# Transformer block with windowed attention, squared-ReLU feed-forward and RMS norms

A Trainium2 kernel in Tile, and a series of changes to it. Each change is traced through the code, then its result is given.

Each operand of the projection and feed-forward matmuls is split into a high and a low float32r part, and `mm3` adds three products of those parts in PSUM. Windowed attention runs as units whose score, transpose and apply steps are interleaved with projection work from `Filler`. The first feed-forward layer, for each of the NQ = 8 column blocks, forms seven products whose left operands `X[p]` and right operands `wops` are half blocks or signed sums of them, and adds them into four outputs through `kept` tiles. A squared ReLU follows, and `put` stores the result to DRAM for the second layer, which `product2` computes in PSUM chains "a", "b" and "c". Tagged pools ("pg" 35, "ws" 3, "pg2" 10, "ab" 3, "tp" 2) reuse their slots, and tracked tile dependencies order the engines.

## The inputs

The reference program's inputs, by name, type and shape:

~~~text
x: float32 [1, 1024, 1024]
norm1_g: float32 [1, 1024]
w_in: float32 [1, 1024, 2304]
sinks_a: float32 [1, 8]
rel_bias_b: float32 [1, 8, 257]
out_norm_a_g: float32 [1, 512]
out_norm_b_g: float32 [1, 512]
w_out: float32 [1, 1024, 1024]
norm2_g: float32 [1, 1024]
w_ff1: float32 [1, 1024, 4096]
w_ff2: float32 [1, 4096, 1024]
final_norm_g: float32 [1024]
~~~

## The kernel

This version passes the check below. Parts that the changes do not touch are left out, as marked.

~~~python
from contextlib import ExitStack
import concourse.bass as bass
import concourse.tile as tile
from concourse import mybir
from concourse._compat import with_exitstack
from concourse.masks import make_identity
F32 = mybir.dt.float32
F32R = mybir.dt.float32r
AF = mybir.ActivationFunctionType
ALU = mybir.AluOpType
PSUM = bass.MemoryType.PSUM
DRAM = bass.MemoryType.DRAM
P = 128
SEQ = 1024
D = 1024
NK = D // P
TB = SEQ // P
HALF = 512
DFF = 4096
NQ = DFF // (4 * P)
HD = 64
EPS = 1e-6
NEG = -1e30
BIG = 3e38
QA0, KA0, VA0, QB0, KB0, VB0 = 0, 512, 640, 768, 1280, 1792
NPAGES = 35
GQ = 2
AHEAD1 = 2
AT_ONCE = 3
AHEAD2 = 2
LOAD2 = 3
LOOK_AHEAD = 2
START_FILL = 3
A_FILL = 7
B_FILL = (11, 14)
LAST_FILL = ((12, 9), (12, 10))
NEXT_AT = {(4, 2): (1, 2), (6, 4): (1, 1, 2, 2), (10, 4): (1, 3, 4, 7)}
POOL_NORM = ((1, 0), (1, 1))
# ... lines 39 to 56 left out
):
    nc = tc.nc
    cp = ctx.enter_context(tc.tile_pool(name="cp", bufs=1))
    main = ctx.enter_context(tc.tile_pool(name="main", bufs=1))
    cv = ctx.enter_context(tc.tile_pool(name="cv", bufs=1))
    small = ctx.enter_context(tc.tile_pool(name="small", bufs=4))
    dp = ctx.enter_context(tc.tile_pool(name="dp", bufs=1, space=DRAM))
    def f(ap):
        return ap.bitcast(F32)
    def page(shape, name, dt=F32R):
        return main.tile(shape, dt, tag="pg", bufs=NPAGES, name=name)
    def stage(shape, name, dt=F32):
        return main.tile(shape, dt, tag="ws", bufs=3, name=name)
    ident = cp.tile([P, P], F32, name="ident")
    make_identity(nc, ident)
    ones = cv.tile([P, 1], F32, name="ones")
    nc.vector.memset(ones, 1.0)
    eps4 = cv.tile([P, 1], F32, name="eps4")
    nc.vector.memset(eps4, EPS / 4)
    nsink = cv.tile([P, 8], F32, name="nsink")
    psink = cv.tile([P, 8], F32, name="psink")
    ogc = cv.tile([P, 8], F32, name="ogc")
    g1c = cv.tile([P, 8], F32, name="g1c")
    nc.scalar.dma_start(g1c, norm1_g)
    warm = cv.tile([P, 1], F32, name="warm")
    nc.scalar.activation(warm, eps4, AF.Sqrt)
    small.tile([P, 120], F32, tag="pad", bufs=1, name="pad")
    last_load = [None]
    def load(dst, src, mark=False):
        ins = nc.sync.dma_start(dst, src)
        if last_load[0] is not None:
            dep = mybir.DependencyInfo(mybir.DependencyClass.NoSync, mybir.DependencyReason.DATA)
            tc.add_manual_dep(ins.ins, last_load[0], dep, reason="program order")
        if mark:
            last_load[0] = ins.ins.name
    pe_order = {"on": False, "last": None}
    def pe(ins):
        if pe_order["on"]:
            if pe_order["last"] is not None:
                dep = mybir.DependencyInfo(mybir.DependencyClass.NoSync, mybir.DependencyReason.DATA)
                tc.add_manual_dep(ins.ins, pe_order["last"], dep, reason="program order")
            pe_order["last"] = ins.ins.name
    def matmul(*args, **kw):
        pe(nc.tensor.matmul(*args, **kw))
    def transpose(*args):
        pe(nc.tensor.transpose(*args))
    def split_l(engine, lo, full, hi):
        engine.tensor_tensor(lo, full, f(hi), ALU.subtract)
    def rstd(ss, n, width, name, r=None):
        if r is None:
            r = small.tile([P, width], F32, tag=f"rs{width}", name=f"r_{name}")
        u = small.tile([P, width], F32, tag=f"ru{width}", bufs=2, name=f"u_{name}")
        w = small.tile([P, width], F32, tag=f"rw{width}", bufs=2, name=f"w_{name}")
        q = small.tile([P, width], F32, tag=f"rq{width}", bufs=2, name=f"q_{name}")
        nc.scalar.activation(u, ss, AF.Sqrt, bias=eps4, scale=1.0 / (4 * n))
        nc.vector.tensor_scalar(w, ss, 1.0 / (4 * n), EPS / 4, ALU.mult, ALU.add)
        nc.vector.reciprocal(q, u)
        if width == 1:
            nc.vector.tensor_scalar(w, w, q, u, ALU.mult, ALU.add)
        else:
            nc.vector.tensor_tensor(w, w, q, ALU.mult)
            nc.vector.tensor_tensor(w, w, u, ALU.add)
        nc.vector.reciprocal(r, w)
        return r
    def mm3(ps, a, b, start, stop, shared=False):
        matmul(ps, a[0], b[0], start=start, stop=False, skip_group_check=shared)
        matmul(ps, a[0], b[1], start=False, stop=False, skip_group_check=shared)
        matmul(ps, a[1], b[0], start=False, stop=stop, skip_group_check=shared)
    def load_weight(src, shape, name, low_engine, cuts=1, pieces=1):
        st = stage(shape, f"st_{name}")
        w = [page(shape, f"w{hl}_{name}") for hl in range(2)]
        def steps():
            n = shape[1] // cuts
            for i in range(0, shape[1], n):
                load(st[:, i : i + n], src[:, i : i + n])
                for j in range(i, i + n, n // pieces):
                    c = slice(j, j + n // pieces)
                    nc.scalar.activation(w[0][:, c], st[:, c], AF.Copy)
                    split_l(low_engine, w[1][:, c], st[:, c], w[0][:, c])
                yield
# ... lines 137 to 141 left out
    def dram(shape, name):
        return dp.tile(shape, F32, tag=name, name=name)
# ... lines 144 to 148 left out
    sp = sp_.enter_context(tc.tile_pool(name="sp", bufs=1))
    sps = sp_.enter_context(tc.tile_pool(name="sps", bufs=1, space=PSUM))
    r1 = cv.tile([P, TB], F32, name="r1")
# ... lines 152 to 155 left out
    def load_xT(t, k):
        if k % 2 == 0:
            xs[t] = sp.tile([P, 2, HALF], F32, tag="xs", bufs=6, name=f"xs{t}{k // 2}")
        src = xs[t][:, k % 2]
        nc.sync.dma_start(src, xT_src[:, k, t * HALF : (t + 1) * HALF])
        gain = g1c[:, k : k + 1]
        hi, lo = (nT[t][hl][k // 2][:, k % 2] for hl in range(2))
        nc.scalar.activation(hi, src, AF.Copy, scale=gain)
        nc.vector.scalar_tensor_tensor(lo, src, gain, f(hi), ALU.mult, ALU.subtract)
    def token_scales(t):
        ss = small.tile([P, 4], F32, tag="ss4", name=f"ss1_{t}")
        for b in range(4):
            tb = 4 * t + b
            xr = sp.tile([P, D], F32, tag="xr", bufs=4, name=f"xr{tb}")
            load(xr, x[tb * P : (tb + 1) * P, :], True)
            nc.scalar.activation(xr, xr, AF.Square, accum_out=ss[:, b : b + 1])
        rstd(ss, D, 4, f"n1_{t}", r1[:, 4 * t : 4 * t + 4])
    def scales_along(t):
        tp = sps.tile([P, HALF], F32, tag="r", bufs=2, name=f"r1_{t}")
        for b in range(4):
            transpose(tp[:, b * P : (b + 1) * P], r1[:, 4 * t + b : 4 * t + b + 1].to_broadcast([P, P]), ident)
        nc.scalar.activation(R1[:, t * HALF : (t + 1) * HALF], tp, AF.Copy)
    def project(acc, w, t, ks=range(NK)):
        for k in ks:
            n = [nT[t][hl][k // 2][:, k % 2, :] for hl in range(2)]
            mm3(acc, (w[0][:, k], w[1][:, k]), n, k == 0, k == NK - 1)
    def place(acc, kind, name, dst, t, low_engine):
        if name == "vA":
            st = page([P, 2, HALF], f"ts_{name}_{t}")
        else:
            st = main.tile([P, 2, HALF], F32R, tag="tst", bufs=2, name=f"ts_{name}_{t}")
# ... lines 187 to 204 left out
    def turn_v(st, name, dst, t, psum, tag, bufs):
        tp = psum.tile([P, 4, 2, HD], F32, tag=tag, bufs=bufs, name=f"vt_{name}_{t}")
        for b in range(4):
            transpose(tp[:, b].rearrange("p a c -> p (a c)"), f(st[:, 0, b * P : (b + 1) * P]), ident)
        hi = dst[t][:, :, :, :HD]
        nc.scalar.activation(hi, tp, AF.Copy)
        split_l(nc.vector, dst[t][:, :, :, HD:], tp, hi)
    def proj_weight(c0, name, low_engine, *cuts):
        return load_weight(w_in[:, c0 : c0 + P].rearrange("(k p) c -> p k c", p=P), [P, NK, P], name, low_engine, *cuts)
    def new_q(name):
        return [page([P, SEQ], f"Q{name}{s}") for s in range(2)]
    def new_k(name):
        return [page([P, SEQ], f"K{name}{s}") for s in range(4)]
    def new_v(name):
        return [page([P, 4, 2, 2 * HD], f"V{name}{t}") for t in range(2)]
    def in_proj(c0, kind, name, dst, new):
# ... lines 221 to 223 left out
        for t in range(2):
            acc = aps.tile([P, HALF], F32, tag="w", bufs=3, name=f"ip_{name}_{t}")
# ... lines 226 to 239 left out
    KA, VA, Q = new_k("A"), new_v("A"), new_q("A0")
    first = [("k", KA0, "kA", KA), ("q", QA0, "qA0", Q), ("v", VA0, "vA", VA)]
    def load_steps(plan):
        for work in plan:
            if isinstance(work, int):
                load_xT(0, work)
            else:
                next(work)
# ... lines 248 to 258 left out
    def first_acc(n, t):
        return sps.tile([P, HALF], F32, tag=f"ip{n}{t}", bufs=1, name=f"ip_{first[n][2]}_{t}")
    def first_place(n, t, acc):
        kind, _, name, dst = first[n]
        return place(acc, kind, name, dst, t, nc.vector)
# ... lines 264 to 284 left out
    aps = ap_.enter_context(tc.tile_pool(name="aps", bufs=1, space=PSUM, reuse_waits="tile"))
    at = ap_.enter_context(tc.tile_pool(name="at", bufs=1, reuse_waits="tile"))
    padF = [at.tile([P, 2, 2 * P], F32R, name=f"padF{i}") for i in range(1)]
    padL = [at.tile([P, 2, 2 * P], F32R, name=f"padL{i}") for i in range(2)]
# ... lines 289 to 293 left out
    def window(kind, i):
        nb = min(i, 1 if kind == "A" else 4) + 1
        return i - nb + 1, nb * P
# ... lines 297 to 309 left out
    def exponentials(kind, i, bias, init, S, pr, nm, sm):
        k0, n = window(kind, i)
        w = (2 if kind == "A" else 5) * P
        bs = bias[:, w - n : w]
        if n > 512:
            v = lambda a: a.rearrange("p (a b) -> p a b", a=2)
            nc.vector.tensor_tensor_reduce(v(pr[:, :n]), S[:, :, :320], v(bs), -1.0, init, ALU.add, ALU.min, nm)
        else:
            nc.vector.tensor_tensor_reduce(pr[:, :n], S[:, 0, :n], bs, -1.0, init, ALU.add, ALU.min, nm)
        nc.scalar.activation(pr[:, :n], pr[:, :n], AF.Exp, bias=nm, scale=-1.0, accum_out=sm)
        return k0, n, pr
    def stats(name):
        return [small.tile([P, 4], F32, tag=t, name=f"{t}_{name}") for t in ("nm", "sm", "rc")]
    def split_transposed(tp, T, lo, hi):
        nc.scalar.activation(T[:, 0, lo:hi], tp, AF.Copy)
        split_l(nc.vector, T[:, 1, lo:hi], tp, T[:, 0, lo:hi])
    sq = {}
    class Pair:
        def __init__(self, kind, j, Q, K, V, y=None):
            self.kind, self.j, self.Q, self.K, self.V, self.y = kind, j, Q, K, V, y
            self.m = j if kind == "A" else 4 + j
            self.bias, self.out = [], {}
        def biases(self):
            if self.bias:
                return self.bias
            for s in range(2):
                h = 2 * self.j + s
                b = at.tile([P, 5 * P], F32, tag="bias", bufs=2, name=f"b_{self.kind}{h}")
# ... lines 338 to 347 left out
        def rows(self, t):
            if t not in self.out:
                self.out[t] = (
                    at.tile([P, HALF], F32, tag="Y", bufs=2, name=f"Y{self.m}_{t}"),
                    at.tile([P, HALF], F32, tag="yc", bufs=1, name=f"yc{self.m}_{t}"),
                )
            return self.out[t]
        def finish(self, t):
            Y, yc = self.out[t]
            c = slice(t * HALF, (t + 1) * HALF)
            if self.j == 0 and t == 0:
                sq[self.kind] = page([P, SEQ], f"sq{self.kind}", F32)
            acc = sq[self.kind][:, c]
            if self.j == 0:
                nc.gpsimd.tensor_tensor(acc, Y, Y, ALU.mult)
            elif self.m == 7 and t == 1:
                nc.scalar.activation(yc, Y, AF.Square)
                nc.vector.tensor_tensor(acc, acc, yc, ALU.add)
            else:
                y2 = page([P, HALF], f"y2{t}_{self.m}", F32)
                nc.gpsimd.tensor_tensor(y2, Y, Y, ALU.mult)
                nc.gpsimd.tensor_tensor(acc, acc, y2, ALU.add)
            if self.y is None:
                y = page([P, 2, HALF], f"y{t}_{self.m}")
                split_y(y, Y, self.m)
                nc.sync.dma_start(yd[self.m, :, t], f(y))
            else:
                split_y(self.y[t], Y, self.m)
    class UnitA:
        def __init__(self, pair, i0):
            self.pair, self.i0, self.name = pair, i0, f"A{pair.j}_{i0}"
            self.first = [lambda s=s: self.score(s) for s in range(2)]
            self.second = [lambda: self.turn(0), lambda: self.turn(1), lambda: self.apply(0), lambda: self.apply(1)]
            self.P = {}
            self.T = {}
            self.banks = [[x for x in ((i0 - 1, (0,)), (i0 + 1, (1,))) if x[0] >= 0], [(i0, (0, 1))]]
        def score(self, s):
            p, j = self.pair, self.pair.j
            if s == 0:
                self.nm, self.sm, self.rc = stats(self.name)
                self.S = aps.tile([P, 2, 2, 2 * P], F32, tag="S", bufs=2, name=f"S_{self.name}")
            pt = at.tile([P, 5 * P], F32, tag="P", bufs=6, name=f"P_{self.name}_{s}")
# ... lines 390 to 401 left out
            for s in range(2):
                c = slice(2 * s, 2 * s + 2)
                nc.scalar.activation(es[:, c], self.nm[:, c], AF.Exp, bias=psink[:, 2 * j + s : 2 * j + s + 1])
            nc.vector.tensor_tensor(self.sm, self.sm, es, ALU.add)
            nc.vector.reciprocal(self.rc, self.sm)
            for (b, s), (k0, n, q) in self.P.items():
                engine = nc.gpsimd if (b, s) in POOL_NORM else nc.vector
                engine.tensor_scalar(q[:, :n], q[:, :n], self.rc[:, 2 * s + b : 2 * s + b + 1], None, ALU.mult)
        def turn(self, u):
            tp = aps.tile([P, HALF], F32, tag="w", bufs=3, name=f"pt_{self.name}_{u}")
            T = self.T[u] = at.tile([P, 2, HALF], F32R, tag="PT", bufs=3, name=f"T_{self.name}_{u}")
            col = 0
            for kb, qs in self.banks[u]:
                for b in qs:
                    for s in range(2):
                        k0, _, q = self.P[b, s]
                        transpose(tp[:, col : col + P], q[:, (kb - k0) * P : (kb - k0 + 1) * P], ident)
                        col += P
            split_transposed(tp[:, :col], T, 0, col)
        def apply(self, u):
            p = self.pair
            if u == 0:
                self.av = aps.tile([P, 2, 2, P], F32, tag="av", bufs=1, name=f"av_{self.name}")
            av = self.av.rearrange("p a b c -> p (a b c)")
            col = 0
            for n, (kb, qs) in enumerate(self.banks[u]):
                w = 2 * P * len(qs)
                for hl in range(2):
                    matmul(
                        av[:, qs[0] * 2 * P : qs[0] * 2 * P + w], p.V[kb // 4][:, kb % 4, p.j // 2],
                        self.T[u][:, hl, col : col + w],
                        start=u == 0 and n == 0 and hl == 0, stop=u == 1 and hl == 1, skip_group_check=True,
                    )
                col += w
# ... lines 436 to 438 left out
            c = slice(self.i0 % 4 * P, (self.i0 % 4 + 2) * P)
            v = lambda a: a.rearrange("p (a b) -> p a b", a=2)
            for s in range(2):
                row = slice(s * HD, (s + 1) * HD)
                nc.scalar.activation(v(yc[row, c]), self.av[HD:, :, s, :], AF.Copy)
                nc.vector.tensor_tensor(v(ym[row, c]), self.av[:HD, :, s, :], v(yc[row, c]), ALU.add)
            if self.i0 % 4 == 2:
                p.finish(self.i0 // 4)
    class UnitB:
        def __init__(self, pair, s, t):
            self.pair, self.s, self.t, self.h = pair, s, t, 2 * pair.j + s
            self.i0, self.name = 4 * t, f"B{self.h}_{t}"
            self.kbs = list(range(max(0, self.i0 - 4), self.i0 + 4))
            self.first = [lambda b=b: self.score(b) for b in range(4)]
            self.second = [lambda n=n: self.step(n) for n in range(len(self.kbs) + 2)]
            self.P = {}
            self.T = {}
        def score(self, b):
# ... lines 457 to 460 left out
            S = aps.tile([P, 2, 512], F32, tag="S", bufs=2, name=f"S_{self.name}_{b}")
            pt = at.tile([P, 5 * P], F32, tag="P", bufs=6, name=f"P_{self.name}_{b}")
# ... lines 463 to 468 left out
        def step(self, n):
            if n < len(self.kbs):
                self.turn(self.kbs[n])
            if n > 1:
                self.apply(self.kbs[n - 2])
        def span(self, kb):
            return range(max(kb, self.i0), min(kb + 4, self.i0 + 3) + 1)
        def turn(self, kb):
            qs = self.span(kb)
            w = len(qs) * P
            tp = aps.tile([P, HALF], F32, tag="w", bufs=3, name=f"pt_{self.name}_{kb}")
            for n, i in enumerate(qs):
                k0, _, q = self.P[i]
                transpose(tp[:, n * P : (n + 1) * P], q[:, (kb - k0) * P : (kb - k0 + 1) * P], ident)
            c0 = (qs[0] - self.i0) * P
            if w == P:
                front = c0 == 0
                pads = padF if front else padL
                T = pads[pad_count[front] % len(pads)]
                pad_count[front] += 1
                lo = 0 if front else P
                c0 -= lo
                split_transposed(tp[:, :w], T, lo, lo + P)
                w = 2 * P
            else:
                T = at.tile([P, 2, HALF], F32R, tag="PT", bufs=3, name=f"T_{self.name}_{kb}")
                split_transposed(tp[:, :w], T, 0, w)
            self.T[kb] = (T, c0, w)
        def apply(self, kb):
            p = self.pair
            first, last = kb == self.kbs[0], kb == self.kbs[-1]
            if first:
                self.av = aps.tile([P, HALF], F32, tag="av", bufs=1, name=f"av_{self.name}")
            T, c0, w = self.T[kb]
            for hl in range(2):
                matmul(
                    self.av[:, c0 : c0 + w], p.V[kb // 4][:, kb % 4, self.s], T[:, hl, :w],
                    start=first and hl == 0, stop=last and hl == 1, skip_group_check=True,
                )
            if not last:
# ... lines 509 to 513 left out
            if self.s:
                engine = nc.vector if p.m == 7 and self.t == 1 else nc.gpsimd
                engine.tensor_tensor(ym, ym, yc, ALU.add)
                p.finish(self.t)
    def split_y(y, src, m):
        gain = ogc[:, m : m + 1]
        nc.scalar.activation(y[:, 0], src, AF.Copy, scale=gain)
        nc.vector.scalar_tensor_tensor(y[:, 1], src, gain, f(y[:, 0]), ALU.mult, ALU.subtract)
    def new_y(m):
        return [page([P, 2, HALF], f"y{t}_{m}") for t in range(2)]
    def group_rstd(kind, psum, tag, bufs, r):
        ps = psum.tile([P, TB], F32, tag=tag, bufs=bufs, name=f"ss_{kind}")
        for tb in range(TB):
            matmul(ps[:, tb : tb + 1], sq[kind][:, tb * P : (tb + 1) * P], ones, start=True, stop=True)
        return rstd(ps, HALF, TB, f"g{kind}", r)
    nc.vector.tensor_scalar(nsink, psink, -1.0, None, ALU.mult)
    def load_y(m):
        y = new_y(m)
        for t in range(2):
            nc.sync.dma_start(f(y[t]), yd[m, :, t])
        return y
    def out_weight(m):
        return load_weight(w_out[m * P : (m + 1) * P, :], [P, D], f"o{m}", pool, 1, 2)
    hres = {}
    def out_proj_step(ps, ys, ws, q, tb, c):
        y = ys[q][tb // 4][:, :, tb % 4 * P : (tb % 4 + 1) * P]
        mm3(ps, (y[:, 0], y[:, 1]), [v[:, c] for v in ws[q]], q == 0, q == 3)
    class Filler:
        def __init__(self):
            self.queue = []
            self.due = 0.0
        def add(self, name, work, started=False):
            self.queue.append([name, work, started])
        def ready(self, n):
            for item in self.queue[:n]:
                if not item[2]:
                    next(item[1])
                    item[2] = True
        def step(self):
            while self.queue:
                self.ready(2)
                try:
                    next(self.queue[0][1])
                    return
                except StopIteration:
                    self.queue.pop(0)
        def steps(self, n):
            self.due += n
            while self.due >= 1:
                self.due -= 1
                self.step()
        def finish(self, name):
            while any(q[0] == name for q in self.queue):
                self.step()
    def interleave(unit, nexts, n_fill):
        rows = len(unit.second)
        at_row = NEXT_AT.get((rows, len(nexts)), [n * rows // len(nexts) for n in range(len(nexts))])
        done = 0
        for r, work in enumerate(unit.second):
            work()
            while done < len(nexts) and at_row[done] <= r:
                nexts[done]()
                done += 1
            fill.steps(n_fill / rows)
    def out_proj_a():
        ys, ws = [], []
# ... lines 580 to 583 left out
        for tb in range(TB):
            h = hres[tb] = page([P, D], f"h{tb}", F32)
            nc.sync.dma_start(h, x[tb * P : (tb + 1) * P, :])
            for dh in range(2):
                c = slice(dh * HALF, (dh + 1) * HALF)
                ps = aps.tile([P, HALF], F32, tag="w", bufs=3, name=f"op_A_{tb}_{dh}")
                for q in range(4):
                    out_proj_step(ps, ys, ws, q, tb, c)
                    if q == 3:
                        nc.vector.scalar_tensor_tensor(h[:, c], ps, rA[:, tb : tb + 1], h[:, c], ALU.mult, ALU.add)
                    yield
    fill = Filler()
    units = []
    fill.add("A1", ahead_A1, True)
    for j in range(4):
        if j > 1:
            fill.add(f"A{j}", in_proj(QA0 + j * P, "q", f"qA{j}", Qs[j], new_q))
        pair = Pair("A", j, Qs[j], KA, VA)
        units += [(UnitA(pair, i0), f"A{j}", A_FILL) for i0 in range(0, TB, 2)]
    y7 = new_y(7)
    for j in range(4):
        Q, K, V = [], [], []
        fill.add(f"B{j}", in_proj(KB0 + j * P, "k", f"kB{j}", K, new_k))
        fill.add(f"B{j}", in_proj(QB0 + j * P, "q", f"qB{j}", Q, new_q))
        fill.add(f"B{j}", in_proj(VB0 + j * P, "v", f"vB{j}", V, new_v))
        pair = Pair("B", j, Q, K, V, y7 if j == 3 else None)
        units += [(UnitB(pair, s, t), f"B{j}", B_FILL[t] if j < 3 else LAST_FILL[t][s]) for t in range(2) for s in range(2)]
    fill.add("out", out_proj_a())
    ahead = []
    def look_ahead(n):
        while len(ahead) < n and todo:
            unit, name, _ = todo.pop(0)
            fill.finish(name)
            ahead.append(unit)
            yield from unit.first
    todo = list(units)
    ys, ws = [], []
    for n, piece in enumerate(look_ahead(LOOK_AHEAD)):
        piece()
        fill.steps(START_FILL)
        if n == 1:
            turn_last(aps, "w", 3)
# ... lines 626 to 635 left out
    rB = small.tile([P, TB], F32, tag="rB", bufs=1, name="rB")
# ... lines 637 to 641 left out
    mp = mp_.enter_context(tc.tile_pool(name="mp", bufs=1, reuse_waits="tile"))
    mps = mp_.enter_context(tc.tile_pool(name="mps", bufs=1, space=PSUM, reuse_waits="tile"))
    def flat(t):
        return t.rearrange("p a b -> p (a b)")
    def page2(shape, name, dt=F32):
        return mp.tile(shape, dt, tag="pg2", bufs=10, name=name)
    def tst(shape, name):
        return main.tile(shape, F32, tag="tst", bufs=2, name=name)
    def pair_psum(name):
        return mps.tile([P, 2, HALF], F32, tag="ab", bufs=3, name=name)
    g2b = mp.tile([P, D], F32, tag="gb", name="g2b")
    nc.sync.dma_start(g2b, norm2_g.partition_broadcast(P))
    opb = {}
    def out_proj_b(tb, qs):
        if 0 in qs:
            opb[tb] = pair_psum(f"op_B_{tb}")
        for q in qs:
            for dh in range(2):
                out_proj_step(opb[tb][:, dh], ys, ws, q, tb, slice(dh * HALF, (dh + 1) * HALF))
            turn()
    rows = {}
    def rows2(tb):
        h = hres.pop(tb)
        ps = flat(opb.pop(tb))
        nc.vector.scalar_tensor_tensor(ps, ps, rB[:, tb : tb + 1], h, ALU.mult, ALU.add)
        ss = small.tile([P, 1], F32, tag="ss", name=f"ss2_{tb}")
        nc.scalar.activation(h, ps, AF.Square, accum_out=ss)
        r = rstd(ss, D, 1, f"n2_{tb}")
        nc.scalar.activation(h, ps, AF.Copy)
        nc.sync.dma_start(hB[tb // 2][:, tb % 2], h)
        if tb % 4 < 2:
            rows[tb] = main.tile([P, 2, HALF], F32, tag="tst", bufs=2, name=f"n2_{tb}")
        else:
            rows[tb] = page([P, 2, HALF], f"n2_{tb}", F32)
        nc.vector.scalar_tensor_tensor(flat(rows[tb]), ps, r, g2b, ALU.mult, ALU.mult)
    X, F, S = {}, {}, {}
    turns = []
    def turn():
        if turns:
            for work in turns.pop(0):
                work()
    def part(n):
        return slice(n * 2 * P, (n + 1) * 2 * P)
    def turned(half, d, n, g):
        tp = mps.tile([P, 2, 2 * P], F32, tag="tp", bufs=2, name=f"tp_{half}{d}_{n}{g}")
        for k in range(2):
            for b in range(2):
                src = rows[4 * half + 2 * n + b][:, d]
                transpose(tp[:, k, b * P : (b + 1) * P], src[:, (2 * g + k) * P : (2 * g + k + 1) * P], ident)
        return tp
    def operand(p, n, g, src, engine):
        if p not in X:
            X[p] = [[page([P, 2, HALF], f"X{p}{hl}{i}") for i in range(2)] for hl in range(2)]
        hi, lo = (X[p][hl][g][:, :, part(n)] for hl in range(2))
        nc.scalar.activation(hi, src, AF.Copy)
        split_l(engine, lo, src, hi)
    def first_half(d, n, g):
        if (d, g) not in F:
            F[d, g] = page2([P, 2, HALF], f"F{d}{g}")
        full = F[d, g][:, :, part(n)]
        nc.scalar.activation(full, turned(0, d, n, g), AF.Copy)
        operand(1 + d, n, g, full, pool)
    def second_half(n, g):
        if g not in S:
            F[2, g] = page([P, 2, HALF], f"F2{g}", F32)
            S[g] = [(page if g else page2)([P, 2, HALF], f"S{i}_{g}", F32) for i in range(4)]
        a11, _, a22 = (F[d, g][:, :, part(n)] for d in range(3))
        nc.scalar.activation(a22, turned(1, 1, n, g), AF.Copy)
        a21 = turned(1, 0, n, g)
        s1, _, s3, _ = (v[:, :, part(n)] for v in S[g])
        dve.tensor_tensor(s1, a21, a22, ALU.add)
        dve.tensor_tensor(s3, a11, a21, ALU.subtract)
    def combined(p, n):
        for g in range(2):
            s1, s2, s3, s4 = (v[:, :, part(n)] for v in S[g])
            a11, a12, a22 = (F[d, g][:, :, part(n)] for d in range(3))
            if p == 6:
                dve.tensor_tensor(s2, s1, a11, ALU.subtract)
            if p == 3:
                dve.tensor_tensor(s4, a12, s2, ALU.subtract)
            operand(p, n, g, {5: s1, 6: s2, 3: s4, 7: s3, 4: a22}[p], dve)
    def steps(*works):
        turns.append([lambda f=f, a=a: f(*a) for f, *a in works])
    chores = {(0, 1): ((6, 0),), (0, 2): ((5, 1), (6, 1)), (1, 1): ((3, 0), (3, 1)), (0, 5): ((7, 0), (7, 1)), (0, 6): ((4, 0), (4, 1))}
    w1s = {}
    def load1(n, blocks=((0, 0), (0, 1), (1, 0), (1, 1))):
        if n < NQ:
            for kh, j in blocks:
                src = w_ff1[kh * HALF : (kh + 1) * HALF, n * HALF + j * 2 * P : n * HALF + (j + 1) * 2 * P]
                w1s[n, kh, j] = (page1 if j else stage)([P, 4, 2 * P], f"w1_{n}_{kh}{j}")
                load(w1s[n, kh, j], src.rearrange("(k p) c -> p k c", p=P))
    def page1(shape, name, dt=F32):
        return page(shape, name, dt)
    def sum_of(a, b, op, name, engine, alloc):
        t = alloc(name)
        engine.tensor_tensor(t, a, b, op)
        return t
    def second_operands(src, made, p, name, engine, alloc):
        if p == 1:
# ... lines 741 to 745 left out
        a, b = {
            5: lambda: (src(0, 1), src(0, 0)),
            6: lambda: (src(1, 1), made[5]),
            7: lambda: (src(1, 1), src(0, 1)),
            4: lambda: (src(1, 0), made[6]),
        }[p]()
        made[p] = sum_of(a, b, ALU.subtract, name, engine, alloc)
        return made[p]
    def split(full, name, engine, alloc):
        w = [alloc(f"{name}{hl}", hl) for hl in range(2)]
        nc.scalar.activation(w[0], full, AF.Copy)
        split_l(engine, w[1], full, w[0])
        return w
    wops, wsum = {}, {}
    def prepare1(n, p, at):
        if n >= NQ or (n, p) in wops:
            return
        made = wsum.setdefault(n, {})
        second = page2 if at < 2 or at > 4 else page1
        t = second_operands(
            lambda i, j: w1s[n, i, j], made, p, f"T{n}_{p}", dve, lambda name: second([P, 4, 2 * P], name)
        )
        wops[n, p] = split(t, f"W{n}_{p}", pool, lambda name, hl: (second if hl else page1)([P, 4, 2 * P], name, F32R))
    chains = {}
    def product1(n, p):
# ... lines 771 to 780 left out
        for u in range(2):
            cols = slice(u * P, (u + 1) * P)
            for k in range(4):
                x2 = [X[p][hl][k // 2][:, k % 2] for hl in range(2)]
                mm3(ps[:, u], (hi[:, k, cols], lo[:, k, cols]), x2, k == 0 and p in (1, 5, 2), k == 3, True)
                if k % 2:
                    turn()
        kept = saved.setdefault(n, {})
        ps = flat(ps)
        if p in (1, 5, 6):
            if p == 5 and n:
                kept[p] = tst([P, 2 * HALF], f"k{n}_{p}")
            else:
                kept[p] = page2([P, 2 * HALF], f"k{n}_{p}")
            nc.scalar.activation(kept[p], ps, AF.Copy)
            return
        v = tst([P, 2 * HALF], f"v{n}") if p == 4 else kept[{3: 6, 7: 5, 2: 1}[p]]
        if p == 7 or (n, p) == (0, 2):
            dve.tensor_tensor(v, ps, v, ALU.add)
            dve.scalar_tensor_tensor(v, v, 0.0, v, ALU.max, ALU.mult)
        else:
            if p != 4:
                dve.tensor_tensor(ps, ps, v, ALU.add)
            nc.scalar.activation(v, ps, AF.Relu)
            dve.tensor_tensor(v, ps, v, ALU.mult)
        if p != 4:
            put(n, {3: 2, 7: 4, 2: 1}[p], v)
            return
        u00, u01, u11, u10 = kept[1], kept[6], kept[5], v
        dve.tensor_tensor(u11, u10, u11, ALU.add)
        put(n, 5, u11)
        dve.tensor_tensor(u10, u00, u10, ALU.subtract)
        put(n, 7, u10)
        dve.tensor_tensor(u00, u11, u00, ALU.subtract)
        put(n, 6, u00)
        dve.tensor_tensor(u01, u01, u00, ALU.subtract)
        put(n, 3, u01)
    def put(n, p, v):
        nc.sync.dma_start(flat(ud[n][p - 1]), v)
    saved = {}
    order1 = [(0, 1), (0, 2), (1, 1)] + [(0, p) for p in (5, 6, 3, 7)] + [(1, 5), (0, 4)]
    order1 += [(1, p) for p in (6, 3, 7, 2, 4)]
    order1 += [(n, p) for n in range(2, NQ) for p in (1, 5, 6, 3, 7, 2, 4)]
    out_proj_b(0, range(3))
    out_proj_b(1, range(3))
    group_rstd("B", mps, "tp", 2, rB)
    out_proj_b(0, (3,))
    out_proj_b(1, (3,))
    rows2(0)
    rows2(1)
    load1(0)
    for tb in range(2, TB):
        if tb in (3, 5):
            for d in range(2):
                for g in range(2):
                    steps((first_half, d, tb // 4, g))
        if tb == 7:
            for g in range(2):
                steps((second_half, 0, g))
                steps()
        out_proj_b(tb, range(4))
        rows2(tb)
        if tb in (4, 5):
            prepare1(0, tb - 3, tb - 4)
        if tb == 5:
            load1(1, ((0, 0),))
    prepare1(1, 1, 2)
    load1(1, ((0, 1), (1, 0), (1, 1)))
    combined(5, 0)
    for _ in range(4):
        steps()
    for g in range(2):
        steps((second_half, 1, g))
        steps()
    u2s, w2s = {}, {}
    def load2u(n, p):
        u2s[n, p] = page([P, 2, HALF], f"u{n}_{p}", F32)
        nc.sync.dma_start(u2s[n, p], ud[n][p - 1])
    def load2w(n, i, j):
        if (n, i, j) not in w2s:
            w2s[n, i, j] = page([P, 2, HALF], f"w2_{n}_{i}{j}", F32)
            src = w_ff2[n * HALF + i * 2 * P : n * HALF + (i + 1) * 2 * P, j * HALF : (j + 1) * HALF]
            nc.sync.dma_start(w2s[n, i, j], src.rearrange("(a p) c -> p a c", p=P))
        return w2s[n, i, j]
# ... lines 865 to 871 left out
    def fetch2(at):
        if at < len(order2):
            _, p, n = order2[at]
            load2u(n, p)
            for ij in reads[p]:
                load2w(n, *ij)
    ops2, made_b, ready2 = {}, {}, set()
    def prepare2(at):
        if at >= len(order2) or order2[at][1:] in ready2:
            return
        _, p, n = order2[at]
        ready2.add((p, n))
        high = lambda name, hl: (page if at <= 3 * GQ else page3)([P, 2, HALF], name, F32R)
        third = lambda name, hl: stage([P, 2, HALF], name, F32R) if hl and at > AHEAD2 else high(name, hl)
        temp = lambda name: page([P, 2, HALF], name, F32)
        a = u2s.pop((n, p))
        b = second_operands(lambda i, j: w2s[n, i, j], made_b.setdefault(n, {}), p, f"Z{n}_{p}", dve, temp)
        ops2[n, p] = split(a, f"U{n}_{p}", pool if p in (1, 2, 3, 4) else dve, high), split(b, f"V{n}_{p}", dve, third)
    for at, (n, p) in enumerate(order1):
        if p == 3 and n > 0:
            load1(n + 1)
        ahead1 = at + (AHEAD1 + 1 if at < AT_ONCE else AHEAD1)
        if ahead1 < len(order1):
            prepare1(*order1[ahead1], ahead1)
        product1(n, p)
        for work in chores.get((n, p), ()):
            combined(*work)
        if n == NQ - 1:
            if p == 6:
# ... lines 901 to 905 left out
    fp = ctx.enter_context(tc.tile_pool(name="fp", bufs=1, reuse_waits="tile"))
    fps = ctx.enter_context(tc.tile_pool(name="fps", bufs=1, space=PSUM, reuse_waits="tile"))
    def page3(shape, name, dt=F32):
        return fp.tile(shape, dt, tag="pg3", bufs=10, name=name)
    acc = {}
    def load_acc(i, j):
        for n in range(2):
            acc[i, j, n] = page([P, 2, HALF], f"C{i}{j}{n}", F32)
            nc.sync.dma_start(acc[i, j, n], hB[2 * i + n][:, :, j * HALF : (j + 1) * HALF])
    gfb = fp.tile([P, D], F32, tag="gb", name="gfb")
    banks, gains = {}, []
    def product2(g, p, n):
        first, last = n == g * GQ, n == (g + 1) * GQ - 1
        chain = "a" if p in (1, 6, 7, 4) else "b" if p == 2 else "c"
        if first and p in (1, 5, 2) and (g, p) != (0, 5):
            for ch in ("a", "c") if (g, p) == (0, 1) else chain:
                banks[ch] = [
                    fps.tile([P, 2, HALF], F32, tag=f"{'ab'[(ch != 'a') ^ g % 2]}{b}", bufs=1, name=f"f2_{g}_{ch}_{b}")
                    for b in range(2)
                ]
        ps = banks[chain]
        (uh, ul), (wh, wl) = ops2.pop((n, p))
        for q in range(4):
            c = slice(q * P, (q + 1) * P)
            for i in range(2):
                mm3(
                    ps[q // 2][:, q % 2], (uh[:, i, c], ul[:, i, c]), (wh[:, i], wl[:, i]),
                    first and i == 0 and p in (1, 5, 2), last and i == 1, True,
                )
        return last
    into = {1: (0, 0), 5: (1, 1), 6: (0, 1), 3: (0, 1), 7: (1, 1), 2: (0, 0), 4: (1, 0)}
    def add_up(p, q2):
        ps = banks["a" if p in (1, 6, 7, 4) else "b" if p == 2 else "c"][q2]
        c = acc[(*into[p], q2)]
        nc.vector.tensor_tensor(flat(c), flat(ps), flat(c), ALU.add)
    def final(tb):
        i, n, b = tb // 4, tb % 4 // 2, tb % 2
        h = [acc[i, j, n][:, b] for j in range(2)]
        tmp = page([P, D], f"fo_{tb}", F32)
        cs = [slice(j * HALF, (j + 1) * HALF) for j in range(2)]
        last = tb == 7
        base = eps4
        u, w, q, r = (small.tile([P, 1], F32, tag=f"{t}f", name=f"{t}f_{tb}") for t in "uwqr")
        for j in (1, 0):
            ss = small.tile([P, 1], F32, tag="ssf", bufs=6, name=f"ssf_{tb}_{j}")
            nc.scalar.activation(tmp[:, cs[j]], h[j], AF.Square, accum_out=ss)
            if j or last:
                (pool if j else dve).tensor_tensor(tmp[:, cs[j]], h[j], gfb[:, cs[j]], ALU.mult)
            if j:
                base = small.tile([P, 1], F32, tag="bsf", bufs=4, name=f"bsf_{tb}")
                dve.tensor_scalar(base, ss, 1.0 / (4 * D), EPS / 4, ALU.mult, ALU.add)
        nc.scalar.activation(u, ss, AF.Sqrt, bias=base, scale=1.0 / (4 * D))
        dve.tensor_scalar(w, ss, 1.0 / (4 * D), base, ALU.mult, ALU.add)
        yield
        dve.reciprocal(q, u)
        dve.tensor_scalar(w, w, q, u, ALU.mult, ALU.add)
        dve.reciprocal(r, w)
        if last:
            dve.tensor_scalar(tmp[:, cs[0]], tmp[:, cs[0]], r, None, ALU.mult)
        else:
            dve.scalar_tensor_tensor(tmp[:, cs[0]], h[0], r, gains[0][:, cs[0]], ALU.mult, ALU.mult)
        nc.scalar.activation(tmp[:, cs[1]], tmp[:, cs[1]], AF.Copy, scale=r)
        for j in range(2):
# ... lines 969 to 971 left out
    def start_final(tb):
        finals.append(final(tb))
        next(finals[-1])
    def end_final():
        next(finals.pop(0))
    for at, (g, p, n) in enumerate(order2[:-GQ]):
# ... lines 978 to 986 left out
        if (g, p) == (NQ // GQ - 1, 3) and n % GQ == GQ - 1:
            gains.append(fps.tile([P, D], F32, tag=f"{'ab'[1 ^ g % 2]}0", bufs=1, name="gains"))
# ... lines 989 to 996 left out
    for q in (0, 2, 1, 3):
        for n in range(n0, n0 + GQ):
            (uh, ul), (wh, wl) = ops2[n, p]
            c = slice(q * P, (q + 1) * P)
            for i in range(2):
                mm3(banks["a"][q // 2][:, q % 2], (uh[:, i, c], ul[:, i, c]), (wh[:, i], wl[:, i]), False, n > n0 and i == 1, True)
        h = acc[1, 0, q // 2][:, q % 2]
        nc.vector.tensor_tensor(h, banks["a"][q // 2][:, q % 2], h, ALU.add)
        if finals:
            end_final()
        start_final(4 + q)
    end_final()
_INS = [
# ... lines 1010 to 1028 left out
def build(arrays):
    import concourse.bacc as _bacc
    nc = _bacc.Bacc("TRN2", target_bir_lowering=False, num_devices=1)
    args = [nc.dram_tensor(f"in_{n}_dram", arrays[n].shape, F32, kind="ExternalInput").ap() for n in _INS]
    args.append(nc.dram_tensor("out_0_dram", (SEQ, D), F32, kind="ExternalOutput").ap())
    with tile.TileContext(nc, schedule_with_timeline_sim=True) as tc:
        kernel_body(tc, *args)
    return nc
def kernel(**inputs):
    from concourse.bass_utils import run_bass_kernel_spmd as _run
    arrays = _lay_out(inputs)
    nc = build(arrays)
    r = _run(nc, [{f"in_{n}_dram": v for n, v in arrays.items()}], core_ids=[0])
    return r.results[0]["out_0_dram"].reshape(1, SEQ, D)
~~~

## The check

Each version is built for the chip and then run in the instruction-level simulator with its race detector on. The run must end, and the outputs must be finite and agree with the reference within bounds. A version can fail by a data race (a PSUM bank conflict among them), a semaphore race, a deadlock, NaN or inf, wrong values, a read of memory that it has not written, or a refusal by the build. The simulator fills memory that was never written with NaN and refuses most reads of bytes that still belong to an earlier tile. Tile gives a tile its slot at its first write; tiles of one tag take their slots in the order in which the code first writes them, while other ready work may be reordered; a deadlock over slots is found when the kernel is built.

## Change 1, to the kernel above

~~~diff
--- before.py
+++ after.py
@@ -722,7 +722,10 @@
             operand(p, n, g, {5: s1, 6: s2, 3: s4, 7: s3, 4: a22}[p], dve)
     def steps(*works):
         turns.append([lambda f=f, a=a: f(*a) for f, *a in works])
-    chores = {(0, 1): ((6, 0),), (0, 2): ((5, 1), (6, 1)), (1, 1): ((3, 0), (3, 1)), (0, 5): ((7, 0), (7, 1)), (0, 6): ((4, 0), (4, 1))}
+    chores = {
+        (0, 1): ((6, 0),), (0, 2): ((5, 1),), (1, 1): ((6, 1),), (1, 2): ((3, 0), (3, 1)), (0, 5): ((7, 0), (7, 1)),
+        (0, 6): ((4, 0), (4, 1)),
+    }
     w1s = {}
     def load1(n, blocks=((0, 0), (0, 1), (1, 0), (1, 1))):
         if n < NQ:
@@ -795,9 +798,13 @@
             nc.scalar.activation(kept[p], ps, AF.Copy)
             return
         v = tst([P, 2 * HALF], f"v{n}") if p == 4 else kept[{3: 6, 7: 5, 2: 1}[p]]
-        if p == 7 or (n, p) == (0, 2):
+        if p == 7 and n:
             dve.tensor_tensor(v, ps, v, ALU.add)
             dve.scalar_tensor_tensor(v, v, 0.0, v, ALU.max, ALU.mult)
+        elif p == 7 or p == 2 and n < 2 or (n, p) == (0, 3):
+            dve.tensor_tensor(v, ps, v, ALU.add)
+            nc.scalar.activation(v, v, AF.Relu)
+            nc.scalar.activation(v, v, AF.Square)
         else:
             if p != 4:
                 dve.tensor_tensor(ps, ps, v, ALU.add)
@@ -818,8 +825,8 @@
     def put(n, p, v):
         nc.sync.dma_start(flat(ud[n][p - 1]), v)
     saved = {}
-    order1 = [(0, 1), (0, 2), (1, 1)] + [(0, p) for p in (5, 6, 3, 7)] + [(1, 5), (0, 4)]
-    order1 += [(1, p) for p in (6, 3, 7, 2, 4)]
+    order1 = [(0, 1), (0, 2), (1, 1), (1, 2)] + [(0, p) for p in (5, 6, 3, 7)] + [(1, 5), (0, 4)]
+    order1 += [(1, p) for p in (6, 3, 7, 4)]
     order1 += [(n, p) for n in range(2, NQ) for p in (1, 5, 6, 3, 7, 2, 4)]
     out_proj_b(0, range(3))
     out_proj_b(1, range(3))
~~~

The change runs product (1, 2) right after (1, 1) and before (0, 5), respaces the chores, and computes some squared ReLUs with scalar activations in place. Two things are to be checked: whether `w1s[1, 1, 0]` can get a "ws" slot without waiting on a "pg" tile first written after `W1_2`, and whether each `X[p]` is fully written by its chore before its first product.

`stage` gives "ws" three buffers, and `load1` sends every block with `j` equal to 0 there. `w1s[0, 0, 0]`, `w1s[0, 1, 0]` and `w1s[1, 0, 0]` fill them; `w1s[1, 1, 0]` is the fourth. The first stays until `T0_5` reads `src(0, 0)`. The second stays until `T0_4`, which needs `made[6]`, hence `T0_5`. The third stays until `T1_5`, a "pg2" tile first written after `T0_6`, which reads `made[5]`.

Now (1, 2) has index 3 in `order1` and (0, 5) index 4, so `second` is `page1` for both: the pages of `W1_2` come before `T0_5` in "pg". Product 2 multiplies `X[2]`, the `d` = 1 contraction half, and joins `kept[1]` in output 1, so `W1_2` is split from `w1s[1, 1, 0]`. `W1_2` waits for that load, the load for `T0_5`, and `T0_5` for `W1_2`.

The four turns of (0, 2) run both `second_half(1, g)`. `X[5]` is complete after (0, 2), `X[6]` after (1, 1), `X[3]` after (1, 2), `X[7]` after (0, 5), `X[4]` after (0, 6), each ahead of its product. The circle over "ws" remains, so the build deadlocks.

Verdict: it deadlocks.

Result: the version deadlocked.

~~~text
DeadlockException: Deadlock detected!
Tile w1_1_10_5113 (needed by I-5114, InstDMACopy from kernel.py::86) is waiting for a slot of tag 'ws' of pool 'main' (bufs=3); all of that tag's slots are held by w1_0_00_4731, w1_0_10_4735, w1_1_00_4987.
If the tiles on a line above must be live at the same time, raise bufs= for their tag or give some of them another tag.
  line 1047, in kernel: nc = build(arrays)
  line 1041, in build: with tile.TileContext(nc, schedule_with_timeline_sim=True) as tc:
~~~

## Change 2, to the kernel above

~~~diff
--- before.py
+++ after.py
@@ -660,12 +660,14 @@
                 out_proj_step(opb[tb][:, dh], ys, ws, q, tb, slice(dh * HALF, (dh + 1) * HALF))
             turn()
     rows = {}
-    def rows2(tb):
+    def rows2(tb, meanwhile=()):
         h = hres.pop(tb)
         ps = flat(opb.pop(tb))
         nc.vector.scalar_tensor_tensor(ps, ps, rB[:, tb : tb + 1], h, ALU.mult, ALU.add)
         ss = small.tile([P, 1], F32, tag="ss", name=f"ss2_{tb}")
         nc.scalar.activation(h, ps, AF.Square, accum_out=ss)
+        for work in meanwhile:
+            work()
         r = rstd(ss, D, 1, f"n2_{tb}")
         nc.scalar.activation(h, ps, AF.Copy)
         nc.sync.dma_start(hB[tb // 2][:, tb % 2], h)
@@ -701,28 +703,33 @@
         full = F[d, g][:, :, part(n)]
         nc.scalar.activation(full, turned(0, d, n, g), AF.Copy)
         operand(1 + d, n, g, full, pool)
+    held = {}
     def second_half(n, g):
         if g not in S:
             F[2, g] = page([P, 2, HALF], f"F2{g}", F32)
-            S[g] = [(page if g else page2)([P, 2, HALF], f"S{i}_{g}", F32) for i in range(4)]
+            S[g] = page2([P, 2, HALF], f"S3_{g}", F32)
         a11, _, a22 = (F[d, g][:, :, part(n)] for d in range(3))
         nc.scalar.activation(a22, turned(1, 1, n, g), AF.Copy)
-        a21 = turned(1, 0, n, g)
-        s1, _, s3, _ = (v[:, :, part(n)] for v in S[g])
-        dve.tensor_tensor(s1, a21, a22, ALU.add)
-        dve.tensor_tensor(s3, a11, a21, ALU.subtract)
+        tp = held[n, g] = turned(1, 0, n, g)
+        dve.tensor_tensor(S[g][:, :, part(n)], a11, tp, ALU.subtract)
+        dve.tensor_tensor(tp, tp, a22, ALU.add)
+    def replace(p, n):
+        for g in range(2):
+            tp = held[n, g]
+            a11, a12, _ = (F[d, g][:, :, part(n)] for d in range(3))
+            if p == 6:
+                dve.tensor_tensor(tp, tp, a11, ALU.subtract)
+            else:
+                dve.tensor_tensor(tp, a12, tp, ALU.subtract)
+    def banked(p, n):
+        for g in range(2):
+            operand(p, n, g, held[n, g], dve)
     def combined(p, n):
         for g in range(2):
-            s1, s2, s3, s4 = (v[:, :, part(n)] for v in S[g])
-            a11, a12, a22 = (F[d, g][:, :, part(n)] for d in range(3))
-            if p == 6:
-                dve.tensor_tensor(s2, s1, a11, ALU.subtract)
-            if p == 3:
-                dve.tensor_tensor(s4, a12, s2, ALU.subtract)
-            operand(p, n, g, {5: s1, 6: s2, 3: s4, 7: s3, 4: a22}[p], dve)
+            operand(p, n, g, (F[2, g] if p == 4 else S[g])[:, :, part(n)], dve)
     def steps(*works):
         turns.append([lambda f=f, a=a: f(*a) for f, *a in works])
-    chores = {(0, 1): ((6, 0),), (0, 2): ((5, 1), (6, 1)), (1, 1): ((3, 0), (3, 1)), (0, 5): ((7, 0), (7, 1)), (0, 6): ((4, 0), (4, 1))}
+    chores = {(0, 6): ((7, 0), (7, 1)), (0, 3): ((4, 0), (4, 1))}
     w1s = {}
     def load1(n, blocks=((0, 0), (0, 1), (1, 0), (1, 1))):
         if n < NQ:
@@ -818,8 +825,8 @@
     def put(n, p, v):
         nc.sync.dma_start(flat(ud[n][p - 1]), v)
     saved = {}
-    order1 = [(0, 1), (0, 2), (1, 1)] + [(0, p) for p in (5, 6, 3, 7)] + [(1, 5), (0, 4)]
-    order1 += [(1, p) for p in (6, 3, 7, 2, 4)]
+    order1 = [(0, 1), (0, 2), (1, 1), (1, 2)] + [(0, p) for p in (5, 6, 3, 7)] + [(1, 5), (0, 4)]
+    order1 += [(1, p) for p in (6, 3, 7, 4)]
     order1 += [(n, p) for n in range(2, NQ) for p in (1, 5, 6, 3, 7, 2, 4)]
     out_proj_b(0, range(3))
     out_proj_b(1, range(3))
@@ -835,23 +842,30 @@
                 for g in range(2):
                     steps((first_half, d, tb // 4, g))
         if tb == 7:
-            for g in range(2):
-                steps((second_half, 0, g))
-                steps()
+            steps((second_half, 0, 0))
+            steps()
+            steps((second_half, 0, 1))
+            steps((banked, 5, 0))
         out_proj_b(tb, range(4))
-        rows2(tb)
+        rows2(tb, [lambda: replace(6, 0)] if tb == 7 else ())
         if tb in (4, 5):
             prepare1(0, tb - 3, tb - 4)
         if tb == 5:
             load1(1, ((0, 0),))
     prepare1(1, 1, 2)
     load1(1, ((0, 1), (1, 0), (1, 1)))
-    combined(5, 0)
-    for _ in range(4):
+    banked(6, 0)
+    replace(3, 0)
+    banked(3, 0)
+    for _ in range(7):
         steps()
-    for g in range(2):
-        steps((second_half, 1, g))
-        steps()
+    steps((second_half, 1, 0))
+    steps()
+    steps((second_half, 1, 1))
+    steps((banked, 5, 1), (replace, 6, 1))
+    steps((banked, 6, 1))
+    steps((replace, 3, 1))
+    steps((banked, 3, 1))
     u2s, w2s = {}, {}
     def load2u(n, p):
         u2s[n, p] = page([P, 2, HALF], f"u{n}_{p}", F32)
~~~

The change keeps the sums for operands 5, 6 and 3 in PSUM, updating them in place through `held`, and runs product (1, 2) right after (1, 1). Two things are to be checked: whether `w1s[1, 1, 0]` can get a "ws" slot before `T0_5` is written, given the "pg" first-write order, and whether both "tp" buffers held for one part are released before the next part's `turned` needs them.

Tag "ws" has three buffers, taken by `w1s[0, 0, 0]`, `w1s[0, 1, 0]` and `w1s[1, 0, 0]`; `w1s[1, 1, 0]` needs a fourth. Their readers still to come are `T0_5`, `T0_4` and `T1_5`. `T0_4` needs `made[6]`, so `T0_5`. `T1_5` is a "pg2" tile behind `T0_6`, which reads `made[5]`. No slot opens before `T0_5`.

`prepare1` gets index 3 for (1, 2) and 4 for (0, 5), so both use `page1`, and "pg" writes the pages of `W1_2` first. Product 2 pairs `X[2]`, contraction half `d` = 1, with the first column half of output 1, so `W1_2` is split from `w1s[1, 1, 0]`. The load waits for `T0_5`, `T0_5` for `W1_2`, and `W1_2` for the load.

For "tp", `banked(3, 0)` is the last reader of `held[0, g]` and stands before the product loop, while seven empty steps put `second_half(1, 0)` at the last turn of (0, 2). Within a part, the tile copied to `a22` frees its buffer for the next `turned`, so two buffers suffice. The deadlock is over "ws" alone.

Verdict: it deadlocks.

Result: the version deadlocked.

~~~text
DeadlockException: Deadlock detected!
Tile w1_1_10_5117 (needed by I-5118, InstDMACopy from kernel.py::86) is waiting for a slot of tag 'ws' of pool 'main' (bufs=3); all of that tag's slots are held by w1_0_00_4731, w1_0_10_4735, w1_1_00_4987.
If the tiles on a line above must be live at the same time, raise bufs= for their tag or give some of them another tag.
  line 1054, in kernel: nc = build(arrays)
  line 1048, in build: with tile.TileContext(nc, schedule_with_timeline_sim=True) as tc:
~~~

## Change 3, to the kernel above

~~~diff
--- before.py
+++ after.py
@@ -795,9 +795,13 @@
             nc.scalar.activation(kept[p], ps, AF.Copy)
             return
         v = tst([P, 2 * HALF], f"v{n}") if p == 4 else kept[{3: 6, 7: 5, 2: 1}[p]]
-        if p == 7 or (n, p) == (0, 2):
+        if p == 7 and n:
             dve.tensor_tensor(v, ps, v, ALU.add)
             dve.scalar_tensor_tensor(v, v, 0.0, v, ALU.max, ALU.mult)
+        elif p == 7 or p == 2 and n < 2 or (n, p) == (0, 3):
+            dve.tensor_tensor(v, ps, v, ALU.add)
+            nc.scalar.activation(v, v, AF.Relu)
+            nc.scalar.activation(v, v, AF.Square)
         else:
             if p != 4:
                 dve.tensor_tensor(ps, ps, v, ALU.add)
~~~

The change computes the squared ReLU of products (0, 7), (0, 3), (0, 2) and (1, 2) as a vector add into `v` followed by scalar Relu and Square in place. Two things are to be checked: whether `ps` after product (0, 7) still holds the unmodified sum that (0, 4) accumulates onto, and whether `v` holds the finished square before `put` and the product 4 combinations read it.

For (0, 7), `p == 7 and n` is false, so the new branch runs. Its only line that names `ps` is `dve.tensor_tensor(v, ps, v, ALU.add)`, which writes `v`, here `kept[5]`. Product 4 passes `k == 0 and p in (1, 5, 2)` as its start, which is false, so it adds onto the sum that product 7 left. No elementwise instruction writes that sum in between, and it stays intact. For products (0, 3), (0, 2) and (1, 2) the branch likewise only reads `ps`.

The three instructions run on one `v`: the add, then Relu in place, then Square in place. Each reads what the one before wrote, so tracked dependencies order them, and `put` reads `v` after the Square. The value is max(x, 0) squared, the same as `max` with 0.0 times `v`. `order1` has (0, 2), (0, 3) and (0, 7) at indices 1, 5 and 6, ahead of (0, 4) at 8, and (1, 2) at 12 ahead of (1, 4) at 13. Product 4 therefore combines finished tiles, and its in-place writes follow the reads by `put`. No tile is added to any tag, so slot counts do not move.

Verdict: it passes the check.

Result: the version passed the check.

## Change 4, to the kernel above

~~~diff
--- before.py
+++ after.py
@@ -660,7 +660,7 @@
                 out_proj_step(opb[tb][:, dh], ys, ws, q, tb, slice(dh * HALF, (dh + 1) * HALF))
             turn()
     rows = {}
-    def rows2(tb):
+    def rows2(tb, meanwhile=()):
         h = hres.pop(tb)
         ps = flat(opb.pop(tb))
         nc.vector.scalar_tensor_tensor(ps, ps, rB[:, tb : tb + 1], h, ALU.mult, ALU.add)
@@ -701,28 +701,33 @@
         full = F[d, g][:, :, part(n)]
         nc.scalar.activation(full, turned(0, d, n, g), AF.Copy)
         operand(1 + d, n, g, full, pool)
+    held = {}
     def second_half(n, g):
         if g not in S:
             F[2, g] = page([P, 2, HALF], f"F2{g}", F32)
-            S[g] = [(page if g else page2)([P, 2, HALF], f"S{i}_{g}", F32) for i in range(4)]
+            S[g] = page2([P, 2, HALF], f"S3_{g}", F32)
         a11, _, a22 = (F[d, g][:, :, part(n)] for d in range(3))
         nc.scalar.activation(a22, turned(1, 1, n, g), AF.Copy)
-        a21 = turned(1, 0, n, g)
-        s1, _, s3, _ = (v[:, :, part(n)] for v in S[g])
-        dve.tensor_tensor(s1, a21, a22, ALU.add)
-        dve.tensor_tensor(s3, a11, a21, ALU.subtract)
+        tp = held[n, g] = turned(1, 0, n, g)
+        dve.tensor_tensor(S[g][:, :, part(n)], a11, tp, ALU.subtract)
+        dve.tensor_tensor(tp, tp, a22, ALU.add)
+    def replace(p, n):
+        for g in range(2):
+            tp = held[n, g]
+            a11, a12, _ = (F[d, g][:, :, part(n)] for d in range(3))
+            if p == 6:
+                dve.tensor_tensor(tp, tp, a11, ALU.subtract)
+            else:
+                dve.tensor_tensor(tp, a12, tp, ALU.subtract)
+    def banked(p, n):
+        for g in range(2):
+            operand(p, n, g, held[n, g], dve)
     def combined(p, n):
         for g in range(2):
-            s1, s2, s3, s4 = (v[:, :, part(n)] for v in S[g])
-            a11, a12, a22 = (F[d, g][:, :, part(n)] for d in range(3))
-            if p == 6:
-                dve.tensor_tensor(s2, s1, a11, ALU.subtract)
-            if p == 3:
-                dve.tensor_tensor(s4, a12, s2, ALU.subtract)
-            operand(p, n, g, {5: s1, 6: s2, 3: s4, 7: s3, 4: a22}[p], dve)
+            operand(p, n, g, (F[2, g] if p == 4 else S[g])[:, :, part(n)], dve)
     def steps(*works):
         turns.append([lambda f=f, a=a: f(*a) for f, *a in works])
-    chores = {(0, 1): ((6, 0),), (0, 2): ((5, 1), (6, 1)), (1, 1): ((3, 0), (3, 1)), (0, 5): ((7, 0), (7, 1)), (0, 6): ((4, 0), (4, 1))}
+    chores = {(0, 5): ((7, 0), (7, 1)), (0, 6): ((4, 0), (4, 1))}
     w1s = {}
     def load1(n, blocks=((0, 0), (0, 1), (1, 0), (1, 1))):
         if n < NQ:
@@ -835,11 +840,12 @@
                 for g in range(2):
                     steps((first_half, d, tb // 4, g))
         if tb == 7:
-            for g in range(2):
-                steps((second_half, 0, g))
-                steps()
+            steps((second_half, 0, 0))
+            steps()
+            steps((second_half, 0, 1))
+            steps((banked, 5, 0))
         out_proj_b(tb, range(4))
-        rows2(tb)
+        rows2(tb, [lambda: replace(6, 0)] if tb == 7 else ())
         if tb in (4, 5):
             prepare1(0, tb - 3, tb - 4)
         if tb == 5:
@@ -852,6 +858,13 @@
     for g in range(2):
         steps((second_half, 1, g))
         steps()
+    steps((banked, 5, 1))
+    steps((replace, 6, 1))
+    steps()
+    steps((banked, 6, 1))
+    steps((replace, 3, 1))
+    steps()
+    steps((banked, 3, 1))
     u2s, w2s = {}, {}
     def load2u(n, p):
         u2s[n, p] = page([P, 2, HALF], f"u{n}_{p}", F32)
~~~

The change keeps the sums for operands 5, 6 and 3 in PSUM through `held`, with `replace` and `banked` queued as steps and `combined` left in `chores` for operands 7 and 4. Two things are to be checked: whether both parts of `X[5]`, `X[6]` and `X[3]` receive their own operand before the products read them, and whether `replace(6, 0)`, passed to `rows2` as `meanwhile`, is executed.

`banked(5, 0)` writes part 0 of `X[5]` at `tb == 7`, but the remaining `combined(5, 0)` writes it again from `S[g]`, which now holds `a11` minus the transposed block, product 7's operand. For `X[6]` the only call is `steps((banked, 6, 1))`, and for `X[3]` only `steps((banked, 3, 1))`. `chores` keeps just 7 and 4. Columns 0 to 255 of `X[6]` and `X[3]` have no writer.

`rows2` gains the parameter `meanwhile`, yet no line of its body uses it, so the lambda with `replace(6, 0)` is never called. Even called, it would change `held` only, with no `banked(6, 0)` behind it.

Each product makes four turns, and `banked(6, 1)` is the twelfth step queued after the loop, the last turn of (1, 1). That first write gives the `X[6]` pages their "pg" slots. Product (0, 5) reads written bytes, so its wrong values would show only in the outputs. Product (0, 6) comes next: its first matmul reads all 512 columns of `X[6][0][0][:, 0]`, and the first 256 still belong to an earlier page. The simulator refuses that read.

Verdict: it reads memory that it has not written, or goes out of bounds.

Result: the version read memory that it had not written, or went out of bounds.

~~~text
RuntimeError: Attempt to read data for sbuf tensor X600_5251 (id: 714) accessed memory that's potentially conflicting with
  - w1_o7_4615 (line 67, id: 618)
~~~
